# First-layer gate modulation columns moved from the Vector engine to GpSimd and ScalarE, with the sync engine's load schedule around the first mixer reordered

A Trainium2 kernel in raw Bass, reviewed for correctness before it was run.

## The reference

~~~python
import math
import jax, jax.numpy as jnp
from jax import lax
import numpy as np
D_MODEL = 1024
BATCH = 1
SEQ = 512
DEPTH = 2
EPS = 1e-6
N_EVEN = (DEPTH + 1) // 2
N_ODD = DEPTH // 2
A_WIDTH = D_MODEL // 2
A_GROUPS = 8
CONV_A_WIDTH = 31
B_WIDTH = D_MODEL // 2
B_HEADS = 4
B_HEAD_DIM = B_WIDTH // B_HEADS
CHUNK = 128
EVEN_IN = 2 * A_WIDTH + 2 * B_WIDTH
EVEN_MIX = A_WIDTH + B_WIDTH
C_WIDTH = D_MODEL
CONV_C_WIDTH = 3
ODD_IN = 3 * C_WIDTH
PEER_HEADS = 8
N_KEYS = 128
N_EXPERTS = N_KEYS * N_KEYS
D_KEY = 256
D_KEY_HALF = D_KEY // 2
PEER_TOPK = 16
PEER_CHUNK = 128
kernel_name = "hybrid_conv_gmlp_shortconv_peer_adaln"
def rms_norm(x, g):
    xf = x.astype(jnp.float32)
    y = xf * lax.rsqrt(jnp.mean(xf * xf, axis=-1, keepdims=True) + EPS)
    return (y * g.astype(jnp.float32)).astype(x.dtype)
def layer_norm(x, g, b):
    xf = x.astype(jnp.float32)
    mu = jnp.mean(xf, axis=-1, keepdims=True)
    var = jnp.mean(jnp.square(xf - mu), axis=-1, keepdims=True)
    y = (xf - mu) * lax.rsqrt(var + EPS)
    return (y * g.astype(jnp.float32) + b.astype(jnp.float32)).astype(x.dtype)
def causal_dwconv(x, w):
    k, ch = w.shape
    return lax.conv_general_dilated(
        x, w.astype(x.dtype)[:, None, :], window_strides=(1,), padding=[(k - 1, 0)],
        dimension_numbers=("NWC", "WIO", "NWC"), feature_group_count=ch)
def modulate(h, shift, scale):
    return h * (1.0 + scale[:, None, :]) + shift[:, None, :]
def conv_gmlp_mixer(h, w_in, conv_w, conv_b, cln_g, cln_b, gln_g, gln_b, ws, bs, w_out):
    bsz, seq, _ = h.shape
    z = h @ w_in.astype(h.dtype)
    za, zb = z[..., :2 * A_WIDTH], z[..., 2 * A_WIDTH:]
    a = za[..., :A_WIDTH] * jax.nn.sigmoid(za[..., A_WIDTH:])
    a = causal_dwconv(a, conv_w) + conv_b.astype(h.dtype)
    a = jax.nn.silu(layer_norm(a, cln_g, cln_b))
    zb = jax.nn.gelu(zb, approximate=False)
    u, v = zb[..., :B_WIDTH], zb[..., B_WIDTH:]
    v = layer_norm(v, gln_g, gln_b)
    v = v.reshape(bsz, seq // CHUNK, CHUNK, B_HEADS, B_HEAD_DIM)
    causal = jnp.tril(jnp.ones((CHUNK, CHUNK), dtype=bool))
    ws_m = jnp.where(causal[None], ws, 0.0).astype(h.dtype)
    mixed = jnp.einsum("hts,bnshc->bnthc", ws_m, v) + bs.T.astype(h.dtype)[None, None, :, :, None]
    bout = u * mixed.reshape(bsz, seq, B_WIDTH)
    return jnp.concatenate([a, bout], axis=-1) @ w_out.astype(h.dtype)
def short_conv_mixer(h, w_in, conv_w, w_out):
    z = h @ w_in.astype(h.dtype)
    gb, gc, xin = z[..., :C_WIDTH], z[..., C_WIDTH:2 * C_WIDTH], z[..., 2 * C_WIDTH:]
    y = gb * causal_dwconv(gc * xin, conv_w)
    return y @ w_out.astype(h.dtype)
def peer(h, wq, subkeys, u_tab, v_tab):
    bsz, seq, d = h.shape
    sk = subkeys.astype(jnp.float32)
    def chunk_fn(hc):
        t = hc.shape[0]
        q = (hc @ wq.astype(hc.dtype)).reshape(t, PEER_HEADS, 2, D_KEY_HALF).astype(jnp.float32)
        s = jnp.einsum("thpk,pnk->thpn", q, sk)
        s1, i1 = lax.top_k(s[:, :, 0], PEER_TOPK)
        s2, i2 = lax.top_k(s[:, :, 1], PEER_TOPK)
        cand = (s1[..., :, None] + s2[..., None, :]).reshape(t, PEER_HEADS, PEER_TOPK * PEER_TOPK)
        best, j = lax.top_k(cand, PEER_TOPK)
        e = (jnp.take_along_axis(i1, j // PEER_TOPK, axis=-1) * N_KEYS
             + jnp.take_along_axis(i2, j % PEER_TOPK, axis=-1))
        gate = jax.nn.softmax(best, axis=-1)
        ue = u_tab[e].astype(hc.dtype)
        act = jax.nn.gelu(jnp.einsum("thkd,td->thk", ue, hc).astype(jnp.float32), approximate=False)
        ve = v_tab[e].astype(hc.dtype)
        return jnp.einsum("thk,thkd->td", (gate * act).astype(hc.dtype), ve)
    out = lax.map(chunk_fn, h.reshape(-1, PEER_CHUNK, d))
    return out.reshape(bsz, seq, d)
def setup_inputs(seed: int = 0) -> dict:
    key = jax.random.key(seed)
    ks = jax.random.split(key, 32)
    f32 = jnp.float32
    nrm = lambda k, shape, s: jax.random.normal(k, shape, f32) * s
    D = D_MODEL
    return {
        "x": nrm(ks[0], (BATCH, SEQ, D), 1.0),
        "c": nrm(ks[1], (BATCH, D), 1.0),
        "mod_w": nrm(ks[2], (DEPTH, D, 6 * D), 0.5 * D ** -0.5),
        "mod_b": nrm(ks[3], (DEPTH, 6 * D), 0.02),
        "norm1_g": 1.0 + nrm(ks[4], (DEPTH, D), 0.02),
        "norm2_g": 1.0 + nrm(ks[5], (DEPTH, D), 0.02),
        "ev_w_in": nrm(ks[6], (N_EVEN, D, EVEN_IN), D ** -0.5),
        "ev_conv_w": nrm(ks[7], (N_EVEN, CONV_A_WIDTH, A_WIDTH), CONV_A_WIDTH ** -0.5),
        "ev_conv_b": nrm(ks[8], (N_EVEN, A_WIDTH), 0.02),
        "ev_cln_g": 1.0 + nrm(ks[9], (N_EVEN, A_WIDTH), 0.02),
        "ev_cln_b": nrm(ks[10], (N_EVEN, A_WIDTH), 0.02),
        "ev_gln_g": 1.0 + nrm(ks[11], (N_EVEN, B_WIDTH), 0.02),
        "ev_gln_b": nrm(ks[12], (N_EVEN, B_WIDTH), 0.02),
        "ev_ws": nrm(ks[13], (N_EVEN, B_HEADS, CHUNK, CHUNK), CHUNK ** -0.5),
        "ev_bs": nrm(ks[14], (N_EVEN, B_HEADS, CHUNK), 0.02),
        "ev_w_out": nrm(ks[15], (N_EVEN, EVEN_MIX, D), EVEN_MIX ** -0.5),
        "od_w_in": nrm(ks[16], (N_ODD, D, ODD_IN), D ** -0.5),
        "od_conv_w": nrm(ks[17], (N_ODD, CONV_C_WIDTH, C_WIDTH), CONV_C_WIDTH ** -0.5),
        "od_w_out": nrm(ks[18], (N_ODD, C_WIDTH, D), C_WIDTH ** -0.5),
        "pk_wq": nrm(ks[19], (DEPTH, D, PEER_HEADS * D_KEY), D ** -0.5),
        "pk_subkeys": nrm(ks[20], (DEPTH, 2, N_KEYS, D_KEY_HALF), D_KEY_HALF ** -0.5),
        "pk_u": nrm(ks[21], (DEPTH, N_EXPERTS, D), D ** -0.5),
        "pk_v": nrm(ks[22], (DEPTH, N_EXPERTS, D), 1.0),
        "final_g": 1.0 + nrm(ks[23], (D,), 0.02),
    }
def reference(x, c, mod_w, mod_b, norm1_g, norm2_g, ev_w_in, ev_conv_w, ev_conv_b, ev_cln_g,
              ev_cln_b, ev_gln_g, ev_gln_b, ev_ws, ev_bs, ev_w_out, od_w_in, od_conv_w, od_w_out,
              pk_wq, pk_subkeys, pk_u, pk_v, final_g):
    c_act = jax.nn.silu(c)
    for l in range(DEPTH):
        mod = c_act @ mod_w[l].astype(c.dtype) + mod_b[l].astype(c.dtype)
        sh1, sc1, g1, sh2, sc2, g2 = jnp.split(mod.astype(x.dtype), 6, axis=-1)
        h = modulate(rms_norm(x, norm1_g[l]), sh1, sc1)
        i = l // 2
        if l % 2 == 0:
            y = conv_gmlp_mixer(h, ev_w_in[i], ev_conv_w[i], ev_conv_b[i], ev_cln_g[i], ev_cln_b[i],
                                ev_gln_g[i], ev_gln_b[i], ev_ws[i], ev_bs[i], ev_w_out[i])
        else:
            y = short_conv_mixer(h, od_w_in[i], od_conv_w[i], od_w_out[i])
        x = x + g1[:, None, :] * y
        h = modulate(rms_norm(x, norm2_g[l]), sh2, sc2)
        x = x + g2[:, None, :] * peer(h, pk_wq[l], pk_subkeys[l], pk_u[l], pk_v[l])
    return rms_norm(x, final_g)
_drawn_inputs = setup_inputs
def setup_inputs(seed=0):
    import zlib
    import numpy as np
    out = dict(_drawn_inputs(seed))
    spreads = {}
    factors = {'ev_cln_g': 3.003,
     'ev_cln_b': 3.17,
     'ev_gln_g': 3.475,
     'ev_gln_b': 3.734,
     'ev_bs': 3.338,
     'final_g': 2.901}
    for name, (base, spread) in spreads.items():
        noise = np.random.default_rng([zlib.crc32(name.encode()), seed]).standard_normal(out[name].shape)
        drawn = base * np.exp(spread * noise) if base else spread * noise
        out[name] = __import__('jax').numpy.asarray(drawn.astype(out[name].dtype))
    for name, factor in factors.items():
        out[name] = (out[name] * factor).astype(out[name].dtype)
    return out
~~~

## The kernel before

This version passed the check below.

Parts that the change does not touch are left out, as marked.

~~~python
from contextlib import ExitStack
import numpy as np
import concourse.bass as bass
from concourse import mybir
F32 = mybir.dt.float32
F32R = mybir.dt.float32r
BF16 = mybir.dt.bfloat16
U32 = mybir.dt.uint32
I32 = mybir.dt.int32
ALU = mybir.AluOpType
ACT = mybir.ActivationFunctionType
AX_X = mybir.AxisListType.X
P = 128
D = 1024
KC = D // P
T = 512
EPS = 1e-6
AC = 512 // P
TAPS = 31
HEADS = 8
TOPK = 16
NK = 128
TB = T // P
LOWEST = -3.0e38
MOD = 2 * 6 * KC
MOD_A = 2 * KC
MOD_G = KC
MOD_B = MOD_G + 2 * KC
MOD_C = MOD - MOD_A - MOD_B
MOD_A_RING = 12
MOD_B_RING = 4
MOD_C_ROUNDS = MOD_C // 2
EV_IN, EV_OUT, OD_IN, OD_OUT = 16, KC, 3 * KC, KC
Q_TILES, EXPERT_TILES = 2 * HEADS, NK
BASE = {}
EVAC = {}
_g = _b = 0
for _name, _n, _banked in [("ev_in", EV_IN, 1), ("ev_out", EV_OUT, 1), ("q0", Q_TILES, 1), ("u0", EXPERT_TILES, 1),
                           ("v0", EXPERT_TILES, 0), ("od_in", OD_IN, 1), ("od_out", OD_OUT, 1), ("q1", Q_TILES, 1),
                           ("u1", EXPERT_TILES, 1), ("v1", EXPERT_TILES, 0)]:
    BASE[_name], EVAC[_name] = _g, _b
    _g += _n
    _b += _n * _banked
TILES = _g
RING = 4
assert all(b % RING == 0 for b in BASE.values())
TILES_PER_BLOCK = 12
GROUP = 8
HALF = 64
ROWS = [(a, TOPK // (a + 1)) for a in range(TOPK // 2)]
OFFS = np.cumsum([0] + [n for _, n in ROWS]).tolist()
NCAND = OFFS[-1] + TOPK // 2
COLS = {}
_c = 0
for _name, _n in [("mod_b", MOD), ("norm1_g", 2 * KC), ("norm2_g", 2 * KC), ("conv_w", AC * TAPS),
                  ("conv_b", AC), ("cln_g", AC), ("cln_b", AC), ("gln_g", AC), ("gln_b", AC),
                  ("od_conv_w", 3 * KC), ("final_g", KC)]:
    COLS[_name] = _c
    _c += _n
NCOLS = _c
def build(nc, stream, mod_rows, x_in, c_in, cols_in, sk_in, ws_in, bs_in, out, act_dram, gate_dram):
    with ExitStack() as ctx:
        def sb(name, shape, dt=F32):
            return ctx.enter_context(nc.sbuf_tensor(name, shape, dt))
        def sem(name):
            return ctx.enter_context(nc.semaphore(name))
        ps = [ctx.enter_context(nc.psum_tensor(f"bank{i}", [P, 512], F32)) for i in range(8)]
# ... lines 68 to 112 left out
        root_t = sb("root_t", [P, 2 * TB])
        def part(at, *dims):
            n = int(np.prod(dims))
            v = shared[:, at:at + n]
# ... lines 117 to 123 left out
        PAD = TAPS - 1
# ... lines 125 to 127 left out
        odd_taps = part(10368, 1, T)
        v_c = part(6272, AC, T)
        u_c = part(8320, AC, T)
        v_tok = part(10368, AC, T)
        z_more = part(12416, 4, T)
# ... lines 133 to 137 left out
        y_slot = part(12416, 2, T)
        q = part(0, Q_TILES, T)
        work = part(0, 2 * HEADS, NK)
        work2 = part(2048, 2 * HEADS, NK)
        pick = part(4096, TOPK, NCAND)
        scores = part(8192, TB, 2 * HEADS, NK)
        gate_st = part(0, 2, NK, HALF)
        g_ring = part(0, RING, T)
        prod = part(2048, 2, T)
        mod_c_ring = part(4096, 2, D)
        mod_b_ring = [oh_j[:].rearrange("p a b c d -> p (a b c d)").bitcast(F32)[:, i * D:(i + 1) * D] for i in range(3)]
        mod_b_ring.append(oh_i[:].rearrange("p a b c -> p (a b c)").bitcast(F32))
        stat = act_ring
        ld = [sem(f"ld{i}") for i in range(RING)]
        act_st = [sem(f"act_st{i}") for i in range(RING)]
        act_ld = [sem(f"act_ld{i}") for i in range(RING)]
        g_ld = [sem(f"g_ld{i}") for i in range(RING)]
        mod_a_ld = [sem(f"mod_a_ld{i}") for i in range(MOD_A_RING)]
        mod_b_ld = [sem(f"mod_b_ld{i}") for i in range(MOD_B_RING)]
        mod_c_ld = [sem(f"mod_c_ld{i}") for i in range(2)]
        g_st = [sem(f"g_st{i}") for i in range(2)]
        names = ("inputs late_inputs c_in consts ws_ready mod_a_done mod_b_done mod_c_done c_ready mod_ready hi_ready lo_ready tile_done evac hh_ready hl_ready "
                 "x_ready sq_ready ssum diag_ready inv_ready t_ready glu_done act_chain dve_chain pool_chain "
                 "tap conv_done ln_mm ln_sqd centred scaled ln_out v_tr v_tok_ready mixed mixed_read bout "
                 "top_step out_ready stored sc_mm sc_ev topk exp_in exp_out tr_mm tr_read "
                 "oh_ready g_mm g_ev p_ready ph_ready pl_ready z_free").split()
        S = {n: sem(n) for n in names}
        def col(name, i):
            return cols[:, COLS[name] + i:COLS[name] + i + 1]
        def modc(l, which, k):
            i = l * 6 * KC + which * KC + k
            return mod[:, i:i + 1]
        def glu_in(c, which):
            return (z, z_more)[c // 2][:, 2 * (c % 2) + which, :]
        def out_bank(k):
            return ps[(k + 5) % 8][:]
        block = ctx.enter_context(nc.Block())
        @block.sync
        def _(sp):
            sp.dma_start(c_row[:], c_in).then_inc(S["c_in"], 16)
            sp.dma_start(x[:], x_in).then_inc(S["inputs"], 16)
            for i in range(MOD_A):
                if i >= MOD_A_RING:
                    sp.wait_ge(S["mod_a_done"], i - MOD_A_RING + 1)
                sp.dma_start(mod_a_ring[:, i % MOD_A_RING, :], mod_rows[MOD_A_ORDER[i]]
                             ).then_inc(mod_a_ld[i % MOD_A_RING], 16)
            def load(grp, s):
                sp.wait_ge(S["hi_ready"], grp * RING + s - RING + 1)
                sp.wait_ge(S["lo_ready"], grp * RING + s - RING + 1)
                sp.dma_start(w_raw[:, s, :], stream[grp * RING + s]).then_inc(ld[s], 16)
            for s in range(RING):
                sp.dma_start(w_raw[:, s, :], stream[s]).then_inc(ld[s], 16)
            sp.dma_start(sk[:], sk_in).then_inc(S["late_inputs"], 16)
            sp.dma_start(ws[:], ws_in).then_inc(S["late_inputs"], 16)
            sp.dma_start(bs[:], bs_in).then_inc(S["late_inputs"], 16)
            def load_mod_b(m):
                s = m % MOD_B_RING
                if m >= MOD_B_RING:
                    sp.wait_ge(S["mod_b_done"], m - MOD_B_RING + 1)
                sp.dma_start(mod_b_ring[s], mod_rows[MOD_A + m]).then_inc(mod_b_ld[s], 16)
            for m in range(MOD_B_RING):
                load_mod_b(m)
            load(1, 0)
            load(1, 1)
            for m in range(MOD_B_RING, MOD_G + MOD_B_RING):
                load_mod_b(m)
            load(1, 2)
            load(1, 3)
            at = BASE["ev_out"] // RING + 1
            with sp.Fori(2, at) as i:
                for s in range(RING):
                    load(i, s)
            for k in range(KC):
                load(at + k // RING, k % RING)
                for m in (MOD_G + MOD_B_RING + 2 * k, MOD_G + MOD_B_RING + 2 * k + 1):
                    if m < MOD_B:
                        load_mod_b(m)
            at += KC // RING
            for l in range(2):
                first = BASE[f"v{l}"] // RING
                with sp.Fori(at, first) as i:
                    for s in range(RING):
                        load(i, s)
                def load_products(j4, s):
                    sp.dma_start(act_ring[:, s, :], act_dram[j4 * RING + s]).then_inc(act_ld[s], 16)
                    sp.dma_start(g_ring[:, s, :].rearrange("p (b t) -> p b t", t=HALF),
                                 gate_dram[:, :, j4 * RING + s, :].rearrange("b p t -> p b t")
                                 ).then_inc(g_ld[s], 16)
                for s in range(RING):
                    load(first, s)
                for r in range(2):
                    sp.wait_ge(g_st[r], 16 * ((l + 1) * T // HALF // 2 + 1))
                for s in range(RING):
                    sp.wait_ge(act_st[s], 16 * (l + 1) * EXPERT_TILES // RING)
                    load_products(0, s)
                def expert_loads(i):
                    for s in range(RING):
                        load(i + first, s)
                        sp.wait_ge(S["p_ready"], i * RING + (l * EXPERT_TILES + s - RING + 1))
                        load_products(i, s)
                rounds = 0
                if l == 0:
                    rounds = MOD_C_ROUNDS
                    for s in range(2):
                        sp.dma_start(mod_c_ring[:, s, :], mod_rows[MOD_A + MOD_B + s]).then_inc(mod_c_ld[s], 16)
                    with sp.Fori(1, rounds) as i:
                        expert_loads(i)
                        for s in range(2):
                            sp.wait_ge(S["mod_c_done"], i * 2 + s - 1)
                            sp.dma_start(mod_c_ring[:, s, :], mod_rows[i * 2 + (MOD_A + MOD_B + s)]
                                         ).then_inc(mod_c_ld[s], 16)
                with sp.Fori(max(rounds, 1), EXPERT_TILES // RING) as i:
                    expert_loads(i)
                at = first + EXPERT_TILES // RING
            for k in range(KC):
                sp.wait_ge(S["out_ready"], k + 1)
                sp.dma_start(out[:, k, :], sq[:, k, :]).then_inc(S["stored"], 16)
            sp.wait_ge(S["stored"], 16 * KC)
        @block.gpsimd
        def _(pool):
            nc.gpsimd.memset(ones[:], 1.0)
            nc.gpsimd.iota(iota_i[:], [[1, P]], base=0, channel_multiplier=0)
            nc.gpsimd.memset(ident[:], 0.0).then_inc(S["pool_chain"], 1)
            pool.wait_ge(S["pool_chain"], 1)
            nc.gpsimd.affine_select(out=ident[:], in_=ident[:], compare_op=ALU.not_equal, fill=1.0, base=0,
                                    pattern=[[-1, P]], channel_multiplier=1).then_inc(S["consts"], 1)
            def make_lo(grp, s):
                pool.wait_ge(S["hi_ready"], grp * RING + s + 1)
                nc.gpsimd.tensor_tensor(w_lo[:, s % 2, :], w_raw[:, s, :], w_hi[:, s % 2, :].bitcast(F32),
                                        ALU.subtract).then_inc(S["lo_ready"], 1)
            for s in range(RING):
                make_lo(0, s)
            pool.wait_ge(S["late_inputs"], 16 * N_LATE_INPUTS)
            nc.gpsimd.affine_select(out=ws[:], in_=ws[:], compare_op=ALU.is_ge, fill=0.0, base=0,
                                    pattern=[[0, AC], [1, P]], channel_multiplier=-1).then_inc(S["ws_ready"], 1)
            mixer_out = BASE["ev_out"] // RING
            with pool.Fori(1, mixer_out) as i:
                for s in range(RING):
                    make_lo(i, s)
            for s in range(RING):
                if s == 2:
                    for c in range(AC):
                        pool.wait_ge(S["hh_ready"], KC + c + 1)
                        nc.gpsimd.tensor_tensor(h_lo[:, c, :], conv[:, c, :], h_hi[:, c, :].bitcast(F32), ALU.subtract
                                                ).then_inc(S["hl_ready"], 1)
                make_lo(mixer_out, s)
            with pool.Fori(mixer_out + 1, TILES // RING) as i:
                for s in range(RING):
                    make_lo(i, s)
        @block.scalar
        def _(act):
            chain = [0]
            def link(ins):
                chain[0] += 1
                ins.then_inc(S["act_chain"], 1)
                act.wait_ge(S["act_chain"], chain[0])
            def make_hi(grp, s, first=False):
                grp, s = grp + s // RING, s % RING
                act.wait_ge(ld[s], grp * 16 + 16)
                if not first:
                    act.wait_ge(S["tile_done"], grp * RING + s - 1)
                nc.scalar.activation(w_hi[:, s % 2, :], w_raw[:, s, :], ACT.Copy).then_inc(S["hi_ready"], 1)
            def evacuate(grp, s, dst, func, bank, **kw):
                act.wait_ge(S["tile_done"], grp * RING + s + 1)
                nc.scalar.activation(dst, ps[bank][:], func, **kw).then_inc(S["evac"], 1)
            def step(g, dst, func, **kw):
                evacuate(g // RING, g % RING, dst, func, g % 2, **kw)
                make_hi(g // RING, g % RING + 2)
            def square(k):
                nc.scalar.activation(sq[:, k, :], x[:, k, :], ACT.Square).then_inc(S["sq_ready"], 1)
            def norm_act(n, shift):
# ... lines 309 to 314 left out
                for k in range(KC):
                    act.wait_ge(S["t_ready"], n * KC + k + 1)
                    nc.scalar.activation(h_hi[:, k, :], sq[:, k, :], ACT.Identity, bias=shift(k)
                                         ).then_inc(S["hh_ready"], 1)
            def ln_squares(m, src):
                for c in range(AC):
# ... lines 321 to 331 left out
            def peer_act(l):
# ... lines 333 to 341 left out
                def expert_step(grp, s):
# ... lines 343 to 346 left out
                    make_hi(grp + first, s + 2)
                    act.wait_ge(S["evac"], EVAC[f"u{l}"] + grp * RING + s + 1)
                    act.dma_start(act_dram[grp * RING + s], act_ring[:, s, :]).then_inc(act_st[s], 16)
                per = TILES_PER_BLOCK // RING
# ... lines 351 to 381 left out
                with act.Fori(at, EXPERT_TILES // RING) as i:
                    for s in range(RING):
                        expert_step(i, s)
                first = BASE[f"v{l}"] // RING
                def prod_hi(grp, s, head=False):
                    grp, s = grp + s // RING, s % RING
                    act.wait_ge(S["p_ready"], grp * RING + (l * EXPERT_TILES + s + 1))
                    if not head:
                        act.wait_ge(S["tile_done"], (grp + first) * RING + s - 1)
                    nc.scalar.activation(h_hi[:, s % 2, :], prod[:, s % 2, :], ACT.Copy).then_inc(S["ph_ready"], 1)
                prod_hi(0, 0, True)
                last = EXPERT_TILES // RING - 1
                with act.Fori(0, last) as i:
                    for s in range(RING):
                        prod_hi(i, s + 1)
                        make_hi(i + first, s + 2)
                for s in range(RING):
                    if s < RING - 1:
                        prod_hi(last, s + 1)
                    if (last + first) * RING + s + 2 < TILES:
                        make_hi(last + first, s + 2)
            act.dma_start(cols[:], cols_in).then_inc(S["inputs"], 16)
            for half in range(2):
                act.sem_inc(g_st[half], 16)
            act.sem_inc(S["g_ev"], 2)
            act.wait_ge(S["c_in"], 16)
            nc.scalar.activation(c_row[:], c_row[:], ACT.Silu).then_inc(S["c_ready"], 1)
            act.wait_ge(S["inputs"], 16 * N_INPUTS)
            for k in range(KC):
                square(k)
            make_hi(0, 0, True)
            make_hi(0, 1, True)
            act.wait_ge(S["mod_ready"], 1)
            norm_act(0, lambda k: modc(0, 0, k))
            for c in range(AC):
                step(2 * c, glu_in(c, 0), ACT.Copy)
                step(2 * c + 1, glu_in(c, 1), ACT.Sigmoid)
            for c in range(AC):
                step(8 + c, v_c[:, c, :], ACT.Gelu)
            for c in range(AC):
                step(12 + c, u_c[:, c, :], ACT.Gelu)
                if c == AC - 2:
                    ln_squares(0, v_c)
            ln_squares(1, conv)
            for c in range(AC):
                act.wait_ge(S["scaled"], c + 1)
                nc.scalar.activation(v_c[:, c, :], v_c[:, c, :], ACT.Identity, bias=col("gln_b", c)
                                     ).then_inc(S["ln_out"], 1)
            for c in range(AC):
                act.wait_ge(S["v_tr"], c + 1)
                nc.scalar.copy(v_tok[:, c, :], ps[2 + c % 2][:]).then_inc(S["v_tok_ready"], 1)
            for c in range(AC):
                act.wait_ge(S["scaled"], AC + c + 1)
                ins = nc.scalar.activation(conv[:, c, :], conv[:, c, :], ACT.Silu, bias=col("cln_b", c))
            link(ins)
            for c in range(AC):
                nc.scalar.activation(h_hi[:, c, :], conv[:, c, :], ACT.Copy).then_inc(S["hh_ready"], 1)
            for c in range(AC):
                act.wait_ge(S["bout"], c + 1)
                nc.scalar.activation(h_hi[:, AC + c, :], u_c[:, c, :], ACT.Copy).then_inc(S["hh_ready"], 1)
            act.wait_ge(S["mod_ready"], 2)
            residual_act("ev_out", 0)
            norm_act(1, lambda k: modc(0, 3, k))
            peer_act(0)
            norm_act(2, lambda k: modc(1, 0, k))
            for c in range(KC):
                g = BASE["od_in"] + 3 * c
                if c >= 1:
                    act.wait_ge(S["z_free"], c)
                for w in range(3):
                    evacuate((g + w) // RING, (g + w) % RING, zc[:, w, :], ACT.Copy, (g + w) % 2)
                    make_hi((g + w) // RING, (g + w) % RING + 2)
            for c in range(KC):
                act.wait_ge(S["z_free"], c + 1)
                nc.scalar.activation(h_hi[:, c, :], y_c[:, c, :], ACT.Copy).then_inc(S["hh_ready"], 1)
            residual_act("od_out", 1)
            norm_act(3, lambda k: modc(1, 3, k))
# ... lines 459 to 461 left out
        def _(dve):
# ... lines 463 to 467 left out
            V = nc.vector
# ... lines 469 to 494 left out
            def norm_dve(n, gain_col, shift):
# ... lines 496 to 498 left out
                for k in range(KC + 2):
                    if k < KC and n:
                        V.scalar_tensor_tensor(out=sq[:, k, :], in0=x[:, k, :], scalar=gain_col(k),
                                               in1=ps[5][:], op0=ALU.mult, op1=ALU.mult
                                               ).then_inc(S["t_ready"] if shift else S["out_ready"], 1)
                    if k >= 2 and shift:
                        c = k - 2
                        dve.wait_ge(S["hh_ready"], HR[n] + c + 1)
                        V.scalar_tensor_tensor(out=h_lo[:, c, :], in0=sq[:, c, :], scalar=shift(c),
                                               in1=h_hi[:, c, :].bitcast(F32), op0=ALU.add, op1=ALU.subtract
                                               ).then_inc(S["hl_ready"], 1)
            def ln_centre(m, src):
                dve.wait_ge(S["ln_mm"], 2 * m + 1)
# ... lines 512 to 521 left out
            def mod_row_sum(w, dst):
                return V.scalar_tensor_tensor(out=w, in0=w, scalar=1.0, in1=c_row[:], op0=ALU.mult, op1=ALU.mult,
                                              accum_out=dst)
            def mod_b(m):
                s = m % MOD_B_RING
                dve.wait_ge(mod_b_ld[s], 16 * (m // MOD_B_RING + 1))
                mod_row_sum(mod_b_ring[s], mod[:, MOD_A + m:MOD_A + m + 1]).then_inc(S["mod_b_done"], 1)
            def residual_dve(name):
                for k in range(KC):
                    if name == "ev_out":
                        mod_b(MOD_G + 2 * k)
                        mod_b(MOD_G + 2 * k + 1)
                    dve.wait_ge(S["evac"], EVAC[name] + k + 1)
                    V.tensor_tensor(x[:, k, :], x[:, k, :], y_slot[:, k % 2, :], ALU.add).then_inc(S["x_ready"], 1)
            def peer_dve(l):
                LINKS = 20
                base = chain[0]
                with dve.Fori(0, TB) as b:
# ... lines 540 to 590 left out
                    for h in range(HEADS):
# ... lines 592 to 595 left out
                        V.tensor_tensor(pick[:], pick[:], code[:, h, :].unsqueeze(1).to_broadcast([P, TOPK, NCAND]),
                                        ALU.mult).then_inc(S["topk"], 1)
                        dve.wait_ge(S["topk"], b * 24 + (l * TB * 24 + 3 * h + 2))
                        V.tensor_reduce(best_e[:, h, :], pick[:], AX_X, ALU.add).then_inc(S["topk"], 1)
# ... lines 600 to 608 left out
                    V.tensor_tensor(gate[:], gate[:], gate_z[:].unsqueeze(2).to_broadcast([P, HEADS, TOPK]),
                                    ALU.mult).then_inc(S["tr_read"], 1)
                    dve.wait_ge(S["tr_mm"], b + (l * TB + 1))
                    V.tensor_copy(i_t[:, bass.ds(b * P, P)], ps[4][:, 0:P])
# ... lines 613 to 659 left out
                if l == 0:
                    rounds = MOD_C_ROUNDS
                    with dve.Fori(0, rounds) as i:
                        products(i)
                        for s in range(2):
                            dve.wait_ge(mod_c_ld[s], i * 16 + 16)
                            mod_row_sum(mod_c_ring[:, s, :], mod[:, bass.ds(i * 2 + (MOD - MOD_C + s), 1)]
                                        ).then_inc(S["mod_c_done"], 1)
                with dve.Fori(rounds, last) as i:
                    products(i)
                if l == 0:
                    dve.wait_ge(S["mod_c_done"], MOD_C)
                    add_bias(MOD_A + MOD_B, MOD_C, mod[:, MOD_A + MOD_B:MOD])
                    norm_gain(2)
                    norm_gain(3).then_inc(S["mod_ready"], 1)
                    dve.wait_ge(S["mod_ready"], 4)
                for s in range(RING):
                    prod_lo(last, s)
                    if s < 2:
                        gated(last, s + 2)
                dve.wait_ge(S["tile_done"], first + EXPERT_TILES)
                for k in range(KC):
                    ins = V.scalar_tensor_tensor(out=x[:, k, :], in0=out_bank(k), scalar=modc(l, 5, k), in1=x[:, k, :],
                                                 op0=ALU.mult, op1=ALU.add)
                    ins.then_inc(S["x_ready"], 1)
            def add_bias(at, n, src):
                link(V.tensor_tensor(mod[:, at:at + n], src, cols[:, COLS["mod_b"] + at:COLS["mod_b"] + at + n],
                                     ALU.add))
            def norm_gain(n):
                l, which = n // 2, n % 2
                at = l * 6 * KC + (1 + 3 * which) * KC
                name = COLS[("norm1_g", "norm2_g")[which]] + l * KC
                return V.scalar_tensor_tensor(out=gain[:, n, :], in0=mod[:, at:at + KC], scalar=1.0,
                                              in1=cols[:, name:name + KC], op0=ALU.add, op1=ALU.mult)
            def mod_a(i):
                m = MOD_A_ORDER[i]
                dve.wait_ge(mod_a_ld[i % MOD_A_RING], 16 * (i // MOD_A_RING + 1))
                mod_row_sum(mod_a_ring[:, i % MOD_A_RING, :], mod[:, m:m + 1]).then_inc(S["mod_a_done"], 1)
            dve.wait_ge(S["consts"], 1)
            V.tensor_copy(iota_bf[:], iota_i[:])
            V.tensor_copy(iota_f[:], iota_i[:])
            dve.wait_ge(S["inputs"], 16 * N_INPUTS)
            dve.wait_ge(S["c_ready"], 1)
            for i in range(KC):
                mod_a(i)
            norm_root(0)
            dve.wait_ge(S["mod_a_done"], KC)
            add_bias(KC, KC, mod[:, KC:2 * KC])
            link(norm_gain(0))
            mod_a(KC)
            dve.wait_ge(S["inv_ready"], 1)
            for k in range(KC):
                V.scalar_tensor_tensor(out=sq[:, k, :], in0=x[:, k, :], scalar=gain[:, 0, k:k + 1], in1=ps[5][:],
                                       op0=ALU.mult, op1=ALU.mult).then_inc(S["t_ready"], 1)
            for i in range(KC + 1, 2 * KC):
                mod_a(i)
            dve.wait_ge(S["mod_a_done"], MOD_A)
            add_bias(0, KC, mod[:, 0:KC])
            dve.sem_inc(S["mod_ready"], 1)
            norm_dve(0, None, lambda k: modc(0, 0, k))
            for m in range(MOD_G):
                mod_b(m)
            dve.wait_ge(S["mod_b_done"], MOD_G)
            add_bias(MOD_A, MOD_G, mod[:, MOD_A:MOD_A + MOD_G])
            dve.sem_inc(S["mod_ready"], 1)
            dve.wait_ge(S["hl_ready"], KC)
            link(V.memset(a_pad[:, :, 0:PAD], 0.0))
            def convolve(c):
                dve.wait_ge(S["evac"], 2 * c + 2)
                V.tensor_tensor(a_pad[:, c, PAD:PAD + T], glu_in(c, 0), glu_in(c, 1), ALU.mult
                                ).then_inc(S["glu_done"], 1)
                dve.wait_ge(S["glu_done"], c + 1)
                sums = (conv[:, c, :], odd_taps[:, 0, :])
                V.tensor_scalar(sums[0], a_pad[:, c, 0:T], col("conv_w", c * TAPS), col("conv_b", c),
                                ALU.mult, ALU.add).then_inc(S["tap"], 1)
                V.tensor_scalar(sums[1], a_pad[:, c, 1:1 + T], col("conv_w", c * TAPS + 1), None,
                                ALU.mult).then_inc(S["tap"], 1)
                for tap in range(2, TAPS):
                    dve.wait_ge(S["tap"], c * TAPS + tap - 1)
                    V.scalar_tensor_tensor(out=sums[tap % 2], in0=a_pad[:, c, tap:tap + T],
                                           scalar=col("conv_w", c * TAPS + tap), in1=sums[tap % 2],
                                           op0=ALU.mult, op1=ALU.add).then_inc(S["tap"], 1)
                dve.wait_ge(S["tap"], (c + 1) * TAPS)
                V.tensor_tensor(sums[0], sums[0], sums[1], ALU.add).then_inc(S["conv_done"], 1)
                dve.wait_ge(S["conv_done"], c + 1)
            for c in range(AC):
                if c == AC - 1:
                    ln_centre(0, v_c)
                convolve(c)
            ln_centre(1, conv)
            dve.wait_ge(S["centred"], 2 * AC)
            for m in range(2):
                dve.wait_ge(S["ln_mm"], 2 * m + 2)
                ins = take_diagonal(m, ln_bank[m], AC * P)
            link(ins)
            inverse_roots(2)
            ln_scale(0, v_c, "gln_g")
            ln_scale(1, conv, "cln_g")
            dve.wait_ge(S["ws_ready"], 1)
            for c in range(AC):
                dve.wait_ge(S["mixed"], c + 1)
                V.tensor_tensor(z[:, c % 2, :].rearrange("p (n t) -> p n t", t=P),
                                ps[6 + c % 2][:].rearrange("p (n t) -> p n t", t=P),
                                bs[:, c:c + 1, :].to_broadcast([P, T // P, P]), ALU.add).then_inc(S["mixed_read"], 1)
                dve.wait_ge(S["mixed_read"], c + 1)
                V.tensor_tensor(u_c[:, c, :], u_c[:, c, :], z[:, c % 2, :], ALU.mult).then_inc(S["bout"], 1)
            dve.wait_ge(S["hl_ready"], KC + AC)
            for c in range(AC, KC):
                dve.wait_ge(S["hh_ready"], KC + c + 1)
                V.tensor_tensor(h_lo[:, c, :], u_c[:, c - AC, :], h_hi[:, c, :].bitcast(F32), ALU.subtract
                                ).then_inc(S["hl_ready"], 1)
            residual_dve("ev_out")
            dve.wait_ge(S["mod_b_done"], MOD_B)
            add_bias(MOD_A + MOD_G, MOD_B - MOD_G, mod[:, MOD_A + MOD_G:MOD_A + MOD_B])
            norm_gain(1).then_inc(S["mod_ready"], 1)
            dve.wait_ge(S["mod_ready"], 3)
            norm_dve(1, lambda k: gain[:, 1, k:k + 1], lambda k: modc(0, 3, k))
            peer_dve(0)
            norm_dve(2, lambda k: gain[:, 2, k:k + 1], lambda k: modc(1, 0, k))
            dve.wait_ge(S["hl_ready"], HR[2] + KC)
            link(V.memset(m_pad[:, :, 0:2], 0.0))
            for c in range(KC):
                m = c % 2
                dve.wait_ge(S["evac"], EVAC["od_in"] + 3 * c + 3)
                link(V.tensor_tensor(m_pad[:, m, 2:2 + T], zc[:, 0, :], zc[:, 1, :], ALU.mult))
                link(V.tensor_scalar(y_c[:, c, :], m_pad[:, m, 0:T], col("od_conv_w", 3 * c), None, ALU.mult))
                for k in (1, 2):
                    link(V.scalar_tensor_tensor(out=y_c[:, c, :], in0=m_pad[:, m, k:k + T],
                                                scalar=col("od_conv_w", 3 * c + k), in1=y_c[:, c, :],
                                                op0=ALU.mult, op1=ALU.add))
                V.tensor_tensor(y_c[:, c, :], y_c[:, c, :], zc[:, 2, :], ALU.mult).then_inc(S["z_free"], 1)
            dve.wait_ge(S["z_free"], KC)
            for c in range(KC):
                dve.wait_ge(S["hh_ready"], 3 * KC + KC + c + 1)
                V.tensor_tensor(h_lo[:, c, :], y_c[:, c, :], h_hi[:, c, :].bitcast(F32), ALU.subtract
                                ).then_inc(S["hl_ready"], 1)
            residual_dve("od_out")
            norm_dve(3, lambda k: gain[:, 3, k:k + 1], lambda k: modc(1, 3, k))
# ... lines 798 to 800 left out
        def _(pe):
            MM = nc.tensor.matmul
            def operands_ready(grp, s):
                pe.wait_ge(S["hi_ready"], grp * RING + s + 1)
                pe.wait_ge(S["lo_ready"], grp * RING + s + 1)
            def project(grp, s, banked, operand=None):
                operands_ready(grp, s)
                if banked is not None:
                    pe.wait_ge(S["evac"], banked - 1)
                o = ps[s % 2][:]
                for k in range(KC):
                    hi = w_hi[:, s % 2, k * P:(k + 1) * P]
                    lo = w_lo[:, s % 2, k * P:(k + 1) * P]
                    if operand is not None:
                        pe.wait_ge(S["hh_ready"], operand * KC + k + 1)
                    MM(o, hi, h_hi[:, k, :], start=(k == 0), stop=False)
                    MM(o, lo, h_hi[:, k, :], start=False, stop=False)
                    if operand is not None:
                        pe.wait_ge(S["hl_ready"], operand * KC + k + 1)
                    ins = MM(o, hi, h_lo[:, k, :], start=False, stop=(k == KC - 1))
                ins.then_inc(S["tile_done"], 1)
            def projections(name, n, operand):
                g, b = BASE[name] // RING, EVAC[name]
# ... lines 824 to 855 left out
            def peer_pe(l):
                projections(f"q{l}", Q_TILES, 2 + 3 * l)
                pe.wait_ge(S["evac"], EVAC[f"u{l}"])
                for grp in range(TB * 4):
                    b = grp // 4
# ... lines 861 to 899 left out
                pe.wait_ge(S["g_ev"], (l + 1) * 2 * T // GROUP + 2)
                pe.wait_ge(S["evac"], banked + EXPERT_TILES - 1)
                def accumulate(grp, s, start, stop):
                    operands_ready(grp + first, s)
                    pe.wait_ge(S["ph_ready"], grp * RING + (l * EXPERT_TILES + s + 1))
                    pe.wait_ge(S["pl_ready"], grp * RING + (l * EXPERT_TILES + s + 1))
                    for k in range(KC):
                        hi = w_hi[:, s % 2, k * P:(k + 1) * P]
                        lo = w_lo[:, s % 2, k * P:(k + 1) * P]
                        if start and k == 4:
                            pe.wait_ge(S["evac"], banked + EXPERT_TILES)
                        MM(out_bank(k), hi, h_hi[:, s % 2, :], start=start, stop=False)
                        MM(out_bank(k), hi, h_lo[:, s % 2, :], start=False, stop=False)
                        ins = MM(out_bank(k), lo, h_hi[:, s % 2, :], start=False, stop=stop)
                    ins.then_inc(S["tile_done"], 1)
                last = EXPERT_TILES // RING - 1
                for s in range(RING):
# ... lines 917 to 920 left out
                for s in range(RING):
                    accumulate(last, s, False, s == RING - 1)
            pe.wait_ge(S["inputs"], 16 * N_INPUTS)
            pe.wait_ge(S["consts"], 1)
            sum_squares(0)
            for g in range(EV_IN):
# ... lines 927 to 934 left out
            for c in range(AC):
# ... lines 936 to 941 left out
                ins.then_inc(S["v_tr"], 1)
            pe.wait_ge(S["ws_ready"], 1)
            for c in range(AC):
                pe.wait_ge(S["v_tok_ready"], c + 1)
# ... lines 946 to 958 left out
N_INPUTS = 2
N_LATE_INPUTS = 3
MOD_A_ORDER = list(range(KC, 2 * KC)) + list(range(KC))
ROOTS_BEFORE = (0, 3, 4, 5, 6)
RESIDUAL = (1, 3)
XR = [0, KC, 2 * KC, 3 * KC, 4 * KC]
HR = [0, 2 * KC, 3 * KC, 5 * KC, 6 * KC]
def kernel(**inputs):
# ... lines 967 to 1011 left out
    args = {n: nc.dram_tensor(n, v.shape, mybir.dt.from_np(v.dtype), kind="ExternalInput").ap()
            for n, v in arrays.items()}
    out = nc.dram_tensor("out", [P, KC, T], F32, kind="ExternalOutput").ap()
    act_dram = nc.dram_tensor("act_dram", [EXPERT_TILES, P, T], F32).ap()
    gate_dram = nc.dram_tensor("gate_dram", [T // HALF, P, NK, HALF], F32).ap()
# ... lines 1017 to 1021 left out
~~~

## The change

The eight gate columns of the modulation vector for the first mixer were computed on the Vector engine just before the convolution, on the critical path. The change spreads them over the input-projection steps: GpSimd multiplies each weight row by the activated conditioning vector, and ScalarE sums the product with `accum_out`, `MOD_G_LAG` tiles behind the projections. The sync engine interleaves weight-tile loads with the modulation-row loads to match. The Vector engine adds only the bias, after the layer-norm scaling.

~~~diff
--- before.py
+++ after.py
@@ -28,8 +28,9 @@
 MOD_B = MOD_G + 2 * KC
 MOD_C = MOD - MOD_A - MOD_B
 MOD_A_RING = 12
 MOD_B_RING = 4
+MOD_G_LAG = 5
 MOD_C_ROUNDS = MOD_C // 2
 EV_IN, EV_OUT, OD_IN, OD_OUT = 16, KC, 3 * KC, KC
 Q_TILES, EXPERT_TILES = 2 * HEADS, NK
 BASE = {}
@@ -155,9 +156,9 @@
         mod_a_ld = [sem(f"mod_a_ld{i}") for i in range(MOD_A_RING)]
         mod_b_ld = [sem(f"mod_b_ld{i}") for i in range(MOD_B_RING)]
         mod_c_ld = [sem(f"mod_c_ld{i}") for i in range(2)]
         g_st = [sem(f"g_st{i}") for i in range(2)]
-        names = ("inputs late_inputs c_in consts ws_ready mod_a_done mod_b_done mod_c_done c_ready mod_ready hi_ready lo_ready tile_done evac hh_ready hl_ready "
+        names = ("mod_g_prod inputs late_inputs c_in consts ws_ready mod_a_done mod_b_done mod_c_done c_ready mod_ready hi_ready lo_ready tile_done evac hh_ready hl_ready "
                  "x_ready sq_ready ssum diag_ready inv_ready t_ready glu_done act_chain dve_chain pool_chain "
                  "tap conv_done ln_mm ln_sqd centred scaled ln_out v_tr v_tok_ready mixed mixed_read bout "
                  "top_step out_ready stored sc_mm sc_ev topk exp_in exp_out tr_mm tr_read "
                  "oh_ready g_mm g_ev p_ready ph_ready pl_ready z_free").split()
@@ -196,21 +197,19 @@
                     sp.wait_ge(S["mod_b_done"], m - MOD_B_RING + 1)
                 sp.dma_start(mod_b_ring[s], mod_rows[MOD_A + m]).then_inc(mod_b_ld[s], 16)
             for m in range(MOD_B_RING):
                 load_mod_b(m)
-            load(1, 0)
-            load(1, 1)
-            for m in range(MOD_B_RING, MOD_G + MOD_B_RING):
+            at = BASE["ev_out"] // RING
+            for g in range(RING, at * RING):
+                load(g // RING, g % RING)
+                m = g - MOD_G_LAG - 2
+                if MOD_B_RING <= m < MOD_G:
+                    load_mod_b(m)
+            for m in range(MOD_G, MOD_G + MOD_B_RING):
                 load_mod_b(m)
-            load(1, 2)
-            load(1, 3)
-            at = BASE["ev_out"] // RING + 1
-            with sp.Fori(2, at) as i:
-                for s in range(RING):
-                    load(i, s)
             for k in range(KC):
                 load(at + k // RING, k % RING)
-                for m in (MOD_G + MOD_B_RING + 2 * k, MOD_G + MOD_B_RING + 2 * k + 1):
+                for m in range(MOD_G + MOD_B_RING + 2 * k, MOD_G + MOD_B_RING + 2 * k + 2):
                     if m < MOD_B:
                         load_mod_b(m)
             at += KC // RING
             for l in range(2):
@@ -270,11 +269,15 @@
             pool.wait_ge(S["late_inputs"], 16 * N_LATE_INPUTS)
             nc.gpsimd.affine_select(out=ws[:], in_=ws[:], compare_op=ALU.is_ge, fill=0.0, base=0,
                                     pattern=[[0, AC], [1, P]], channel_multiplier=-1).then_inc(S["ws_ready"], 1)
             mixer_out = BASE["ev_out"] // RING
-            with pool.Fori(1, mixer_out) as i:
-                for s in range(RING):
-                    make_lo(i, s)
+            for g in range(RING, EV_IN):
+                make_lo(g // RING, g % RING)
+                m = g - MOD_G_LAG
+                if 0 <= m < MOD_G:
+                    tile = mod_b_ring[m % MOD_B_RING]
+                    pool.wait_ge(mod_b_ld[m % MOD_B_RING], 16 * (m // MOD_B_RING + 1))
+                    nc.gpsimd.tensor_tensor(tile, tile, c_row[:], ALU.mult).then_inc(S["mod_g_prod"], 1)
             for s in range(RING):
                 if s == 2:
                     for c in range(AC):
                         pool.wait_ge(S["hh_ready"], KC + c + 1)
@@ -412,16 +415,23 @@
             make_hi(0, 0, True)
             make_hi(0, 1, True)
             act.wait_ge(S["mod_ready"], 1)
             norm_act(0, lambda k: modc(0, 0, k))
-            for c in range(AC):
-                step(2 * c, glu_in(c, 0), ACT.Copy)
-                step(2 * c + 1, glu_in(c, 1), ACT.Sigmoid)
-            for c in range(AC):
-                step(8 + c, v_c[:, c, :], ACT.Gelu)
-            for c in range(AC):
-                step(12 + c, u_c[:, c, :], ACT.Gelu)
-                if c == AC - 2:
+            for g in range(EV_IN):
+                c, which = g // 2, g % 2
+                if c < AC:
+                    step(g, glu_in(c, which), (ACT.Copy, ACT.Sigmoid)[which])
+                elif g < 3 * AC:
+                    step(g, v_c[:, g - 2 * AC, :], ACT.Gelu)
+                else:
+                    step(g, u_c[:, g - 3 * AC, :], ACT.Gelu)
+                m = g - MOD_G_LAG
+                if 0 <= m < MOD_G:
+                    act.wait_ge(S["mod_g_prod"], m + 1)
+                    tile = mod_b_ring[m % MOD_B_RING]
+                    nc.scalar.activation(tile, tile, ACT.Copy, accum_out=mod[:, MOD_A + m:MOD_A + m + 1]
+                                         ).then_inc(S["mod_b_done"], 1)
+                if g == EV_IN - 2:
                     ln_squares(0, v_c)
             ln_squares(1, conv)
             for c in range(AC):
                 act.wait_ge(S["scaled"], c + 1)
@@ -716,13 +726,8 @@
             dve.wait_ge(S["mod_a_done"], MOD_A)
             add_bias(0, KC, mod[:, 0:KC])
             dve.sem_inc(S["mod_ready"], 1)
             norm_dve(0, None, lambda k: modc(0, 0, k))
-            for m in range(MOD_G):
-                mod_b(m)
-            dve.wait_ge(S["mod_b_done"], MOD_G)
-            add_bias(MOD_A, MOD_G, mod[:, MOD_A:MOD_A + MOD_G])
-            dve.sem_inc(S["mod_ready"], 1)
             dve.wait_ge(S["hl_ready"], KC)
             link(V.memset(a_pad[:, :, 0:PAD], 0.0))
             def convolve(c):
                 dve.wait_ge(S["evac"], 2 * c + 2)
@@ -754,8 +759,11 @@
             link(ins)
             inverse_roots(2)
             ln_scale(0, v_c, "gln_g")
             ln_scale(1, conv, "cln_g")
+            dve.wait_ge(S["mod_b_done"], MOD_G)
+            add_bias(MOD_A, MOD_G, mod[:, MOD_A:MOD_A + MOD_G])
+            dve.sem_inc(S["mod_ready"], 1)
             dve.wait_ge(S["ws_ready"], 1)
             for c in range(AC):
                 dve.wait_ge(S["mixed"], c + 1)
                 V.tensor_tensor(z[:, c % 2, :].rearrange("p (n t) -> p n t", t=P),
~~~

## The check

The check is the build for the chip, then a run in the instruction-level simulator with its race detector on. The run must end, and the outputs must be finite and agree with the reference within bounds. The ways it can end:

A. it passes
B. a data race: two accesses to the same memory (SBUF, PSUM or DRAM) that nothing orders, a PSUM bank conflict among them
C. a semaphore race: a wait that different increments can meet, or an increment or clear that is not ordered with a wait and can change what the wait sees
D. deadlock or hang: instructions wait on each other for ever, whether the build finds the cycle, the simulator stops, or the run times out
E. NaN or inf turns up in an output or on the way
F. wrong values: finite, but they differ from the reference by more than the check allows
G. a read of memory that was never written or still holds another tile's data, or an access out of bounds
H. the build refuses the kernel: no space, an operand or instruction that the hardware rules do not allow, or a check of the builder such as low-precision accumulation
I. the chip stops the program with an error

## The review, before the run

Constants: KC=8, MOD_G=8, MOD_B=24, MOD_B_RING=4, RING=4, EV_IN=16, so `BASE["ev_out"]`=16.

**Gate pipeline, tiles m = 0..7.**
- DMA to Pool: `pool.wait_ge(mod_b_ld[m % MOD_B_RING], 16 * (m // MOD_B_RING + 1))`. Safe.
- Pool to ScalarE: `act.wait_ge(S["mod_g_prod"], m + 1)`. Safe.
- ScalarE to the next DMA: `mod_b_done >= m - 3`. A slot is reloaded only after its sum, and each `mod_b_ld` has one transfer in flight.
- `c_row`: Pool does not wait on `c_ready`. Its first product follows `make_lo` of tile 5, whose hi comes after ScalarE waited on `mod_ready`. DVE raised that after `c_ready`. Ordered.
- `mod` columns 16..23: ScalarE writes them, and DVE reads them after `mod_b_done >= MOD_G`. Safe.
- `mod_b_done`: ScalarE gives 1..8 and DVE gives 9..24. DVE starts only after waiting for 8, so no wait is ambiguous.

**Order inside the sixteen steps.** Sum m follows ScalarE step m+5. Product m follows `make_lo` of tile m+5, whose hi was made in step m+3. Reload m (4..7) follows `load` of tile m+7 and needs sum m-4, which follows step m+1. No cycle there. The loads for m = 8..11 wait for `mod_b_done` 5..8, given after steps 9..12. Those steps need tiles up to 14, and 4..15 are already issued. Safe.

**Sync engine at the boundary: least trust.** The old code set `at` to `BASE["ev_out"] // RING + 1` = 5. It loaded all of tiles 16..19 before any row load that waits on the residual stage. The new code has `at` = 4, so the KC loop starts at tile 16:
- k=0: `load(4, 0)` brings tile 16. Next comes `load_mod_b(12)`, which waits for `mod_b_done >= 9`, and then `load_mod_b(13)`, which waits for 10.
- k=1: only here does `load(4, 1)` bring tile 17.

The ninth increment of `mod_b_done` comes only from DVE's `mod_b(MOD_G + 2 * k)` at k=0 of `residual_dve("ev_out")`. ScalarE supplies exactly eight.

Can DVE get there without tile 17?
- ScalarE's `step(15, ...)` ends with `make_hi(3, 5)`, that is group 4, s=1. It waits for `ld[1] >= 80`. Tiles 1, 5, 9 and 13 have brought `ld[1]` to 64; tile 17 would make 80. ScalarE stops before `ln_squares(1, conv)`, the layer-norm outputs and all later `hh_ready` increments.
- Pool runs `make_lo(mixer_out, 1)` before its s == 2 block and waits for `hi_ready >= 18`. Only 17 hi tiles exist. It never reaches the conv `h_lo` work that raises `hl_ready`.
- DVE, before `residual_dve`, must pass `dve.wait_ge(S["hl_ready"], KC + AC)`, and earlier the second layer norm's `ln_mm` waits, fed by the missing squares. It cannot pass.

The cycle closes. Sync waits for DVE's ninth `mod_b_done`, DVE waits on ScalarE and Pool, both of those need tile 17, and tile 17's load sits behind sync's blocked wait. No other code loads it. The order is static, so timing cannot avoid it. The earlier version escaped because its first blocked row load came after tile 20.

**Other checks.**
- Tile coverage is contiguous: 4..15, then 16..23, then `at` = 6 for the query tiles.
- `link` counts are unchanged in total, since `add_bias` only moved. `mod_ready` still reaches 2 before ScalarE's residual stage in program order.
- The ring storage (`oh_j`, `oh_i`) was already held by modulation rows through the mixer, so later use there adds no new alias.
- Pool operands are SBUF fp32 tiles of equal shape. One semaphore is added.
- Numerics: the sum moves to ScalarE's fp32 accumulator, a rounding-level difference.

Nothing before the stall looks like a race, an illegal operand or an unwritten read.

Chances: A 2%, B 2%, C 1%, D 92%, E 0.5%, F 1%, G 0.5%, H 1%, I 0%.

Forecast: D

## The result

The version deadlocked.

~~~text
DeadlockException: Deadlock detected!
simulate(): machine quiescent with 59 timeline(s) still parked — deadlock:
  core 0 I-141: parked on SemWait { wait: SyncWait { sync_type: semaphore, id: 143, ant_name: Some("mod_b_done"), wait_mode: sem_ge_imm, wait_value: Some(9), wait_reg: None }, receive_overhead_ns: 0 }
  core 0 I-3977: parked on SemWait { wait: SyncWait { sync_type: semaphore, id: 165, ant_name: Some("ln_mm"), wait_mode: sem_ge_imm, wait_value: Some(4), wait_reg: None }, receive_overhead_ns: 7 }
  core 0 I-3978: parked on DeviceAcquire { device: Engine { engine: DVE, component: WAIT_STAGE }, role: OTHER, parts: DeviceParts { mask: 65535, mode: 0 } }
  core 0 I-3979: parked on DeviceAcquire { device: Engine { engine: DVE, component: WAIT_STAGE }, role: OTHER, parts: DeviceParts { mask: 65535, mode: 0 } }
  core 0 I-3980: parked on DeviceAcquire { device: Engine { engine: DVE, component: WAIT_STAGE }, role: OTHER, parts: DeviceParts { mask: 65535, mode: 0 } }
  core 0 I-3982: parked on DeviceAcquire { device: Engine { engine: DVE, component: WAIT_STAGE }, role: OTHER, parts: DeviceParts { mask: 65535, mode: 0 } }
  core 0 I-3984: parked on DeviceAcquire { device: Engine { engine: DVE, component: WAIT_STAGE }, role: OTHER, parts: DeviceParts { mask: 65535, mode: 0 } }
  core 0 I-3986: parked on DeviceAcquire { device: Engine { engine: DVE, component: WAIT_STAGE }, role: OTHER, parts: DeviceParts { mask: 65535, mode: 0 } }
  core 0 I-3988: parked on DeviceAcquire { device: Engine { engine: DVE, component: WAIT_STAGE }, role: OTHER, parts: DeviceParts { mask: 65535, mode: 0 } }
  core 0 I-3990: parked on DeviceAcquire { device: Engine { engine: DVE, component: WAIT_STAGE }, role: OTHER, parts: DeviceParts { mask: 65535, mode: 0 } }
  core 0 I-3998: parked on DeviceAcquire { device: Engine { engine: DVE, component: ISSUE_QUEUE }, role: OTHER, parts: DeviceParts { mask: 65535, mode: 0 } }
  core 0 I-6822: parked on DeviceAcquire { device: Engine { engine: PE, component: WAIT_STAGE }, role: OTHER, parts: DeviceParts { mask: 65535, mode: 0 } }
  core 0 I-6822: parked on SemWait { wait: SyncWait { sync_type: semaphore, id: 166, ant_name: Some("ln_sqd"), wait_mode: sem_ge_imm, wait_value: Some(5), wait_reg: None }, receive_overhead_ns: 29 }
  core 0 I-6824: parked on DeviceAcquire { device: Engine { engine: PE, component: WAIT_STAGE }, role: OTHER, parts: DeviceParts { mask: 65535, mode: 0 } }
  core 0 I-6826: parked on DeviceAcquire { device: Engine { engine: PE, component: WAIT_STAGE
~~~

## The repair

A later version passed the same check. Against the failing version:

~~~diff
--- before.py
+++ after.py
@@ -192,26 +192,24 @@
             sp.dma_start(ws[:], ws_in).then_inc(S["late_inputs"], 16)
             sp.dma_start(bs[:], bs_in).then_inc(S["late_inputs"], 16)
             def load_mod_b(m):
                 s = m % MOD_B_RING
                 if m >= MOD_B_RING:
                     sp.wait_ge(S["mod_b_done"], m - MOD_B_RING + 1)
                 sp.dma_start(mod_b_ring[s], mod_rows[MOD_A + m]).then_inc(mod_b_ld[s], 16)
             for m in range(MOD_B_RING):
                 load_mod_b(m)
-            at = BASE["ev_out"] // RING
+            at = BASE["ev_out"] // RING + 1
             for g in range(RING, at * RING):
                 load(g // RING, g % RING)
                 m = g - MOD_G_LAG - 2
-                if MOD_B_RING <= m < MOD_G:
+                if MOD_B_RING <= m < MOD_G + MOD_B_RING:
                     load_mod_b(m)
-            for m in range(MOD_G, MOD_G + MOD_B_RING):
-                load_mod_b(m)
             for k in range(KC):
                 load(at + k // RING, k % RING)
                 for m in range(MOD_G + MOD_B_RING + 2 * k, MOD_G + MOD_B_RING + 2 * k + 2):
                     if m < MOD_B:
                         load_mod_b(m)
             at += KC // RING
             for l in range(2):
                 first = BASE[f"v{l}"] // RING
                 with sp.Fori(at, first) as i:
~~~

## Which parts matter

Each of these was run through the same check:

- only the part of the repair at lines 201 to 201 (from `at = BASE["ev_out"] // RING`) of the failing version: passed the check
- only the part of the repair at lines 205 to 208 (from `if MOD_B_RING <= m < MOD_G:`) of the failing version: deadlocked, as before

## Why

The fault is the order of loads on the sync engine at the boundary between the input projections and `ev_out`. `BASE["ev_out"]` is 16, so `at = BASE["ev_out"] // RING` is 4. The loop `for g in range(RING, at * RING)` therefore stops after tile 15. The `KC` loop then starts with `load(at + k // RING, k % RING)` for tile 16, followed by `load_mod_b(12)`. Tile 17 is loaded only in the next trip, k=1.

`load_mod_b(12)` waits for `m - MOD_B_RING + 1` = 9. That is the message `mod_b_done` with `wait_value: Some(9)`, and no other row has that value. ScalarE gives exactly eight increments, for m = 0 to 7. The ninth can come only from DVE, in `mod_b(MOD_G + 2 * k)` at k=0 of `residual_dve("ev_out")`.

The cycle, each wait placed before what its engine owes:

- **Sync** stands at `mod_b_done` >= 9. The load of tile 17 comes later in its code.
- **ScalarE** reaches step 15, whose `make_hi` is for tile 17 (group 4, s=1). It waits for `ld[1]` >= 80, while tiles 1, 5, 9 and 13 have brought it to 64. `ln_squares(1, conv)` comes after that.
- **PE** is parked on `ln_sqd` >= 5. With AC = 4 squares per layer norm, the fifth is the first one of `ln_squares(1, conv)`.
- **DVE** is parked on `ln_mm` >= 4. That is `2 * m + 2` with m=1, so it passed `ln_centre(1, conv)`, which needs 3, and waits for PE's sums of the missing squares. `residual_dve("ev_out")`, with the ninth `mod_b_done`, comes later in its code.

Sync waits for DVE, DVE for PE, PE for ScalarE and ScalarE for sync. Pool's `make_lo` of tile 17 also needs that tile's hi part.

The version before had `at` = 5 there. It had loaded tiles up to 19, and also tile 20 at k=0, before the same wait for 9. Nothing that DVE needs before row 8's sum lies beyond tile 17. The move of the gate sums to Pool and ScalarE is not the cause: the wait for 9 and its holder are the same in both versions, and the repair leaves that move alone.

**Repair.** The part at line 201, which puts `+ 1` back on `at`, passed alone. The loop now loads tiles 4 to 19, and tile 20 precedes `load_mod_b(12)`. This cures the fault, because the load that closed the cycle is now issued before the wait.

The part at lines 205 to 208 deadlocked alone. Together with the line 201 part, it moves row loads 8 to 11 from after the tile loop into it. With `at` still 4, the boundary order of tile 16, row 12, tile 17 is unchanged. By count, g ends at 15 there, so m ends at 8 and rows 9 to 11 would never be loaded. The run stopped "as before", so that second defect is read from the code and no run isolates it. Beside the line 201 part, this one is not needed for the check. Whether it gains time is not shown.

The printed message is cut off, so the parked waits of ScalarE and Pool come from the code. The bodies of `ln_squares` and of PE's layer-norm sums are left out. The `ln_sqd` and `ln_mm` values agree with the account.

## On a chip

A chip would very likely hang too, because the cycle consists of plain semaphore waits in fixed program orders and no timing resolves it. The Trainium skill's "Debugging Trainium Hangs" names unsatisfiable semaphore waits as a usual cause of kernel hangs, which end in an execution timeout; no chip run is shown.

## The review in hindsight

The review was right. The step that decided it was writing out sync's issue order at the new `at`: tile 16, then `load_mod_b(12)` waiting for 9, then tile 17 at k=1. It then asked who gives the ninth `mod_b_done`, and whether that engine can get there without tile 17. The numbers for `ld[1]`, 64 against 80, hold by the code.

It named `dve.wait_ge(S["hl_ready"], KC + AC)` first as DVE's obstacle and the `ln_mm` waits as the earlier one. The tool shows DVE stopped at the earlier one, at value 4. The review did not spell out the PE link (`ln_sqd` >= 5) and covered it with "fed by the missing squares". The cycle is the same either way.

## What to carry to other kernels

When loads for two consumers share one in-order issuing engine, write out its issue order across every changed loop boundary. At each blocking wait, list the loads still behind it and check whether the engine that must release the wait needs any of them first, directly or through other engines. Count the prefetch distance of consumers as well: here `make_hi` ran two tiles ahead, so ScalarE's step for the last input projection already waited for a tile of the next stage. A start index that is one group smaller can keep every tile covered and still close a cycle.
